# A change to a kernel

A Trainium2 kernel in raw Bass. Each change is traced through the code before it is run; then its result is given, and at the end why.

## The inputs

From the reference program:

~~~python
D_MODEL = 1024
BATCH = 1
SEQ = 1024
DEPTH = 1
D_MIX = D_MODEL
D_PLE = 256
DA = D_MIX // 2
HA = 4
DA_V = DA // HA
DA_QK = DA_V // 2
DB = D_MIX - DA
HB = 16
DB_H = DB // HB
D_IN = 3 * DA + 3 * DB
GRID_W = 64
WIN_R = 8
WIN_C = 16
Q_COLS = 16
K_COLS = 32
ROPE_THETA = 10000.0
EPS = 1e-6
Q_BLOCK = 128
NEG = -1e30
N_GROUPS = 4
EXPERTS_PER_GROUP = 8
N_EXPERTS = N_GROUPS * EXPERTS_PER_GROUP
TOP_K = 2
D_EXPERT = 512
MOE_BLOCK = 128
DEPTH_2 = 2
CHUNK = 64
D_MIX_2 = D_MODEL
D_RET = D_MIX_2 // 2
D_SB = D_MIX_2 - D_RET
RET_HEADS = 4
RET_HEAD_DIM = D_RET // RET_HEADS
SB_HEADS = 8
SB_HEAD_DIM = D_SB // SB_HEADS
ROPE_BASE = 10000.0
ADA_SCALE = 0.2
SPLIT_SIZES = [D_RET] * 4 + [D_SB] * 4
D_IN_2 = sum(SPLIT_SIZES)
_drawn_inputs = setup_inputs
def setup_inputs(seed=0):
    out = dict(first_inputs(seed))
    for name, value in second_inputs(seed + 1).items():
        if name != "x":
            out[name + "_2"] = value
    return out
def setup_inputs(seed=0):
    import zlib
    import numpy as np
    out = dict(_drawn_inputs(seed))
    spreads = {}
    factors = {'g_qa': 2.821,
     'g_ka': 2.707,
     'lam_q1': 2.734,
     'lam_k2': 6.045,
     'g_sub': 3.097,
     'g_qb': 8.0,
     'g_kb': 8.0,
     'rpb': 3.646,
     'g_ffn': 2.7,
     'g_plg': 8.0,
     'g_ple': 6.71,
     'norm_g_2': 8.0,
     'b_ada_2': 4.494,
     'final_g_2': 2.797}
    for name, (base, spread) in spreads.items():
        noise = np.random.default_rng([zlib.crc32(name.encode()), seed]).standard_normal(out[name].shape)
        drawn = base * np.exp(spread * noise) if base else spread * noise
        out[name] = __import__('jax').numpy.asarray(drawn.astype(out[name].dtype))
    for name, factor in factors.items():
        out[name] = (out[name] * factor).astype(out[name].dtype)
    return out
~~~

## The kernel

This version passes the check below. Parts that the changes do not touch are left out, as marked.

~~~python
import concourse.bass as bass
import numpy as np
from concourse import mybir
from contextlib import ExitStack
F = mybir.dt.float32
R = mybir.dt.float32r
BF = mybir.dt.bfloat16
I32 = mybir.dt.int32
ACT = mybir.ActivationFunctionType
ALU = mybir.AluOpType
X = mybir.AxisListType.X
P = 128
SEQ = 1024
DM = 1024
NT = SEQ // P
KT = DM // P
CH = 512
EPS = 1e-6
BIG = 1e30
class Scope:
# ... lines 21 to 27 left out
    def sb(self, name, shape, dt=F):
        return self.stack.enter_context(self.nc.sbuf_tensor(f"{self.tag}_{name}", shape, dt))
    def sem(self, name):
        self.handles.append(self.nc.alloc_semaphore(name=f"{self.tag}_{name}"))
        return self.handles[-1]
    def pool_sem(self, name):
        return self.nc.alloc_semaphore(name=f"{self.tag}_{name}")
    def sems(self, name, n):
        return [self.sem(f"{name}{i}") for i in range(n)]
# ... lines 37 to 42 left out
def load_early(engine, k, w, first):
    engine.dma_start(k.early[:], w[:, first * CH:(first + 1) * CH].rearrange("(k p) n -> p k n", p=P)).then_inc(k.early_loaded, 16)
    k.early_loads += 1
# ... lines 46 to 67 left out
        raw = [k.early, s.sb("raw", [P, KT, CH])]
# ... lines 69 to 71 left out
        psT = [k.ps[:, b:b + 2, :].rearrange("p b n -> p (b n)") for b in (0, 4)]
        x_loaded = s.pool_sems("x_loaded", 2)
        raw_loaded, stored, extra_loaded = (s.sems(n, 2) for n in ("raw_loaded", "stored", "extra_loaded"))
        rows_loaded, consts_loaded = s.sem("rows_loaded"), s.sem("consts_loaded")
# ... lines 76 to 80 left out
        rows, consts = [], []
# ... lines 82 to 173 left out
            def take(t, p):
                act.wait_ge(x_turned, t + 1)
                act.copy(xh[:, 0:NK, bass.ds(t * P, P)], psT[p][:, 0:NK * P].rearrange("p (k n) -> p k n", k=NK)).then_inc(x_hi, 1)
# ... lines 177 to 260 left out
            def take(t, p):
                dve.wait_ge(x_hi, t + 1)
                cols = bass.ds(t * P, P)
                dve.tensor_tensor(xl[:, 0:NK, cols], psT[p][:, 0:NK * P].rearrange("p (k n) -> p k n", k=NK),
                                  xh[:, 0:NK, cols].bitcast(F), ALU.subtract).then_inc(x_lo, 1)
# ... lines 266 to 368 left out
            def turn(t):
                p = t % 2
                if norm:
                    pe.wait_ge(x_ready, t + 1)
                else:
                    pe.wait_ge(x_loaded[p], 16 * (t // 2 + 1))
                if t >= 2:
                    pe.wait_ge(x_lo, t - 1)
                for kt in range(NK):
                    last = pe.transpose(psT[p][:, kt * P:(kt + 1) * P], x[p][:, kt * P:(kt + 1) * P], k.ident[:])
                last.then_inc(x_turned, 1)
# ... lines 380 to 408 left out
N_EXPERTS = N_GROUPS * PER_GROUP
BR = 96
# ... lines 411 to 414 left out
LAYERS = 2
D_PLE = 256
def router_phase(nc, k, src, gain, w_rg, w_re, consts, logit_fold, token_ids, p_src, w_ple, g_ple, ple):
    NL = N_GROUPS + N_EXPERTS
# ... lines 419 to 421 left out
    with ExitStack() as stack:
# ... lines 423 to 427 left out
        HALF = P // 2
        w_group, w_expert, wr = s.sb("w_group", [P, KT, N_GROUPS]), s.sb("w_expert", [P, KT, N_EXPERTS]), s.sb("wr", [P, KT, HALF])
        halves, fold = [s.sb(f"halves{p}", [P, P]) for p in range(2)], s.sb("fold", [P, NL])
# ... lines 431 to 451 left out
        blocks, upto, first = (s.sb(n, [P, N_EXPERTS]) for n in ("blocks", "upto", "first"))
# ... lines 453 to 456 left out
        psT = [k.ps[:, b:b + 2, :].rearrange("p b n -> p (b n)") for b in (0, 6)]
# ... lines 458 to 461 left out
        factor = [s.sb(f"factor{t}", [P, DM]) for t in range(NT)]
        w_p, gain_p = s.sb("w_p", [P, KP, DM]), s.sb("gain_p", [P, DM])
        p_ss, p_ms, p_sd, p_rs = (s.sb(n, [P, NT]) for n in ("p_ss", "p_ms", "p_sd", "p_rs"))
        psP = [k.ps[:, b, :] for b in (5, 2)]
# ... lines 466 to 471 left out
        consts_loaded, cleared, spare_written = (s.sem(n) for n in ("consts_loaded", "cleared", "spare_written"))
# ... lines 473 to 529 left out
            def take(t, p):
                act.wait_ge(x_turned, t + 1)
                if t >= 2:
                    act.wait_ge(halved, t - 1)
                act.copy(xt[p][:], psT[p]).then_inc(x_out, 1)
# ... lines 535 to 565 left out
            def turn(t):
                pe.wait_ge(x_ready, t + 1)
                if t >= 2:
                    pe.wait_ge(x_out, t - 1)
                for kt in range(KT):
                    last = pe.transpose(psT[t % 2][:, kt * P:(kt + 1) * P], x[t % XB][:, kt::KT], k.ident[:])
                last.then_inc(x_turned, 1)
# ... lines 573 to 737 left out
def expert_phase(nc, k, w1, w3, w2, h, after):
    HK = KT // 2
    YK = D_EXPERT // P
# ... lines 741 to 743 left out
    HM, YM = D_EXPERT // 4 * 3, DM // 4 * 3
    HQ, YQ = D_EXPERT // 4, DM // 4
    with ExitStack() as stack:
# ... lines 747 to 749 left out
        idx, row, idx_own, row_own, nothing = (s.sb(n, [BR, 3], I32) for n in ("idx", "row", "idx_own", "row_own", "nothing"))
# ... lines 751 to 912 left out
        def _(pe):
# ... lines 914 to 921 left out
            def up(n):
# ... lines 923 to 925 left out
                for j in range(4):
                    pe.wait_ge(h_loaded[j], 16 * (n + 1))
                    o = psH[j // 2]
                    for q in range(HK):
                        kt = (j % 2) * HK + q
                        first, end = kt == 0, kt == KT - 1
# ... lines 932 to 945 left out
            def down(n):
# ... lines 947 to 949 left out
                for j in range(2):
                    pe.wait_ge(y_loaded[j], 16 * (n + 1))
                    for i in range(HY):
                        q = j * HY + i
                        first, end = q == 0, q == YK - 1
                        for half in range(2):
                            cols = slice(0, CH) if half == 0 else slice(CH, YM)
# ... lines 957 to 973 left out
HA, DQK, DV = 4, 64, 128
LAM_INIT = 0.8 - 0.6
def diff_attention_phase(nc, k, proj, dst, lams, g_sub, rpb, c, w_ada, b_ada, norm_g, mod):
    TILES = HA * NT
    with ExitStack() as stack:
# ... lines 979 to 981 left out
        q_hi, q_lo, k_hi, k_lo = ([s.sb(f"{n}{b}", [P, SEQ], R) for b in range(2)] for n in ("q_hi", "q_lo", "k_hi", "k_lo"))
        TURN_AT = 2
# ... lines 984 to 988 left out
        neg_max = [s.sb(f"neg_max{c}", [P, 1]) for c in range(2)]
        total = [[s.sb(f"total{c}_{b}", [P, 1]) for b in range(2)] for c in range(2)]
# ... lines 991 to 997 left out
        psS = [k.ps[:, 2 * c:2 * c + 2, :].rearrange("p b n -> p (b n)") for c in range(2)]
        psT = [k.ps[:, 4 + i, :] for i in range(2)]
        psO = k.ps[:, 6, 0:DV]
        consts_loaded, loaded = s.sem("consts_loaded"), s.sems("loaded", 3)
        turned, taken, lowered = s.sem("turned"), s.sem("taken"), s.sem("lowered")
        scored, maxed, exped, inverted = (s.sems(n, 2) for n in ("scored", "maxed", "exped", "inverted"))
# ... lines 1004 to 1007 left out
        cleared, bias_laid, squared = s.sem("cleared"), s.pool_sem("bias_laid"), s.sem("squared")
        bias = s.sb("bias", [P, PAIRS, OFFS, GRID])
        rpb_sb = s.sb("rpb", [HB, OFFS * (2 * WIN_C - 1)])
        WB, GROUPS = 4, 4
        GP, SPAN = P // GROUPS, 3 * DM * LAYERS // HA
# ... lines 1013 to 1030 left out
        def _(sp):
# ... lines 1032 to 1046 left out
            for h in range(1, HA):
                first = [i * HA * DV + h * DV for i in range(3)]
# ... lines 1049 to 1065 left out
        def _(pool):
# ... lines 1067 to 1069 left out
            for g in range(GROUPS):
                part = slice(g * GP, (g + 1) * GP)
# ... lines 1072 to 1094 left out
        def _(pe):
# ... lines 1096 to 1103 left out
            def score(i):
                h, t = divmod(i, NT)
                if i > 0:
                    pe.wait_ge(exped[0], i)
                    pe.wait_ge(exped[1], i)
                if t == 0:
                    pe.wait_ge(lowered, 4 * (h + 1))
                for n in range(2):
                    for i_pass, (q, kk) in enumerate(((q_hi, k_hi), (q_lo, k_hi), (q_hi, k_lo))):
                        for c in range(2):
                            half = slice(c * DQK, (c + 1) * DQK)
                            last = pe.matmul(psS[c][:, n * CH:(n + 1) * CH], q[h % 2][half, t * P:(t + 1) * P],
                                             kk[h % 2][half, n * CH:(n + 1) * CH], start=(i_pass == 0), stop=(i_pass == 2))
                            if n == 1 and i_pass == 2:
                                last.then_inc(scored[c], 1)
            pe.wait_ge(c_done, 1)
            def turn(h, g):
                i, b = divmod(g, 2)
                pe.wait_ge(loaded[i], 16 * (h + 1))
                if g > 1 and h == 0:
                    pe.wait_ge(lowered, g - 1)
                for q in range(4):
                    last = pe.transpose(psT[b][:, q * P:(q + 1) * P], qk_raw[i][:, 4 * b + q, :], k.ident[:])
                last.then_inc(turned, 1)
# ... lines 1128 to 1161 left out
        def _(act):
            def exps(i, c):
                act.wait_ge(maxed[c], i + 1)
                if i > 1:
                    act.wait_ge(w_ready, i - 1)
                act.activation(e[c][i % 2][:], psS[c], ACT.Exp, bias=neg_max[c][:],
                               accum_out=total[c][i % 2][:]).then_inc(exped[c], 1)
# ... lines 1169 to 1183 left out
            act.activation(edots[:], dots[:], ACT.Exp).then_inc(edots_done, 1)
            def take_high(h, g):
                act.wait_ge(turned, 4 * h + g + 1)
                to = (q_hi, k_hi)[g // 2][h % 2][:, (g % 2) * CH:(g % 2 + 1) * CH]
                act.activation(to, psT[g % 2], ACT.Copy, scale=DQK ** -0.5 if g < 2 else 1.0).then_inc(taken, 1)
            for g in range(4):
                take_high(0, g)
            for i in range(2):
                for c in range(2):
                    exps(i, c)
            for i in range(TILES):
                h, t = divmod(i, NT)
                take_turned(i)
                if i + 2 < TILES:
                    for c in range(2):
                        exps(i + 2, c)
                take_rows(i, h, t)
                g = t - TURN_AT
                if h + 1 < HA and 0 <= g < 4:
                    take_high(h + 1, g)
                if t == NT - 1:
                    act.wait_ge(ada_used, KT * (h + 1))
                    act.copy(m_row[:, h, :], psM).then_inc(row_taken, 1)
# ... lines 1207 to 1210 left out
        def _(dve):
# ... lines 1212 to 1216 left out
            dve.wait_ge(consts_loaded, 16 * 5)
            for i in range(2):
                link(dve.tensor_tensor(prod[i][:], lam_b[2 * i][:], lam_b[2 * i + 1][:], ALU.mult))
                dve.tensor_reduce(dots[:, i:i + 1], prod[i][:], X, ALU.add).then_inc(dots_done, 1)
            link(dve.tensor_scalar(gs[:], gs[:], 1.0 - LAM_INIT, None, ALU.mult))
            dve.wait_ge(edots_done, 1)
            link(dve.tensor_tensor(neg_lam[:], edots[:, 1:2], edots[:, 0:1], ALU.subtract))
            link(dve.tensor_scalar(neg_lam[:], neg_lam[:], -LAM_INIT, None, ALU.add))
            def maxima(i):
                for c in range(2):
                    dve.wait_ge(scored[c], i + 1)
                    if i > 0:
                        dve.wait_ge(exped[c], i)
                    dve.tensor_reduce(neg_max[c][:], psS[c], X, ALU.max, negate=True).then_inc(maxed[c], 1)
            def combine(i, t):
                dve.wait_ge(exped[1], i + 1)
                dve.wait_ge(exped[0], i + 1)
                if i > 0:
                    dve.wait_ge(w_turned, 2 * i)
                dve.reciprocal(inv_1[:], total[1][t % 2][:]).then_inc(inverted[1], 1)
                dve.wait_ge(inverted[1], i + 1)
                dve.scalar_tensor_tensor(out=coef[:], in0=inv_1[:], scalar=total[0][t % 2][:], in1=neg_lam[:],
                                         op0=ALU.mult, op1=ALU.mult).then_inc(coef_done, 1)
                dve.wait_ge(coef_done, i + 1)
                dve.scalar_tensor_tensor(out=w[:], in0=e[1][t % 2][:], scalar=coef[:], in1=e[0][t % 2][:],
                                         op0=ALU.mult, op1=ALU.add).then_inc(w_ready, 1)
            def invert(i, t):
                if i > 1:
                    dve.wait_ge(o_out, i - 1)
                dve.reciprocal(inv[t % 2][:], total[0][t % 2][:]).then_inc(inverted[0], 1)
            def squares(i, h, t):
# ... lines 1248 to 1250 left out
                o = o_all[:, t, bass.ds(h * DV, DV)]
                dve.tensor_tensor(junk[:], o, o, ALU.mult).then_inc(squared, 1)
                dve.wait_ge(squared, i + 1)
                dve.tensor_reduce(sq[:, i:i + 1], junk[:], X, ALU.add).then_inc(sq_done, 1)
            def take_low(h, g):
                dve.wait_ge(taken, 4 * h + g + 1)
                cols = slice((g % 2) * CH, (g % 2 + 1) * CH)
                dve.scalar_tensor_tensor(out=(q_lo, k_lo)[g // 2][h % 2][:, cols], in0=psT[g % 2],
                                         scalar=DQK ** -0.5 if g < 2 else 1.0,
                                         in1=(q_hi, k_hi)[g // 2][h % 2][:, cols].bitcast(F),
                                         op0=ALU.mult, op1=ALU.subtract).then_inc(lowered, 1)
            for g in range(4):
                take_low(0, g)
            maxima(0)
            for i in range(TILES):
                h, t = divmod(i, NT)
# ... lines 1267 to 1270 left out
                g = t - TURN_AT - 1
                if h + 1 < HA and 0 <= g < 4:
                    take_low(h + 1, g)
                if i >= 2:
                    squares(i - 2, (i - 2) // NT, (i - 2) % NT)
            for i in range(TILES - 2, TILES):
                squares(i, i // NT, i % NT)
            dve.wait_ge(sq_done, TILES)
            dve.tensor_scalar(ms[:], sq[:], 1.0 / DV, EPS, ALU.mult, ALU.add).then_inc(ms_done, 1)
            dve.wait_ge(sd_done, 1)
            link(dve.reciprocal(rs[:], sd[:]))
            for t in range(NT):
                for h in range(HA):
                    o = o_all[:, t, h * DV:(h + 1) * DV]
                    i = NT * h + t
                    dve.scalar_tensor_tensor(out=o, in0=o, scalar=rs[:, i:i + 1], in1=gs[:],
                                             op0=ALU.mult, op1=ALU.mult).then_inc(final, 1)
HB, DB_H, GRID, ROWS, WIN_R, WIN_C = 16, 32, 64, 16, 8, 16
OFFS = 2 * WIN_R - 1
PAIRS = HB // 2
QUADS = HB // 4
def lay_bias(pool, k, bias, rpb_sb, rpb, cleared, laid):
    pool.memset(bias[:], BIG).then_inc(cleared, 1)
    pool.dma_start(rpb_sb[:], rpb.rearrange("h r w -> h (r w)")).then_inc(laid, 16)
    pool.wait_ge(laid, 16)
    pool.tensor_scalar(rpb_sb[:], rpb_sb[:], -1.0, None, ALU.mult).then_inc(cleared, 1)
    pool.wait_ge(cleared, 2)
    pool.dma_start(k.neg_rpb.rearrange("h r w -> h (r w)"), rpb_sb[:]).then_inc(laid, 16)
    pool.wait_ge(laid, 32)
    pool.dma_start(k.bias_rows, bias[:]).then_inc(laid, 16)
    pool.wait_ge(laid, 48)
    src = k.neg_rpb.rearrange("(p h) r w -> h p r w", h=2)
    def one(c, first, off):
        for h in range(2):
            pool.dma_start(k.bias_rows[bass.ds(c + h * GRID, 1), :, :, bass.ds(first, WIN_C)],
                           src[h:h + 1, :, :, bass.ds(off, WIN_C)]).then_inc(laid, 16)
    half = WIN_C // 2
    last = GRID - WIN_C
    with pool.Fori(0, half) as c:
        one(c, 0, WIN_C - 1 - c)
    with pool.Fori(half, last + half) as c:
        one(c, c - half, half - 1)
    with pool.Fori(last + half, GRID) as c:
        one(c, last, last - c + WIN_C - 1)
    pool.wait_ge(laid, 16 * (2 * GRID + 3))
def neighbourhood_phase(nc, k, proj, consts, after):
    Q0, K0, V0 = 3 * 512, 4 * 512, 5 * 512
# ... lines 1318 to 1329 stand in the diff
        spread = [s.sb(f"spread{a}", [P, QC]) for a in range(2)]
        inv_T = [s.sb(f"inv_T{a}", [P, GRID]) for a in range(2)]
        neg_max = [[s.sb(f"neg_max{a}{b}", [P, 1]) for b in range(2)] for a in range(2)]
        total = [s.sb(f"total{a}", [P, 2]) for a in range(2)]
        inv = [s.sb(f"inv{a}", [P, 2]) for a in range(2)]
        own = s.sb("own", [P, QC])
        fold = s.sb("fold", [P, GRID])
        spare = s.sb("spare", [P, 3])
# ... lines 1338 to 1345 stand in the diff
            "multiplied", "inverted", "spread_done", "factor_out", "row_out"))
        block = s.block()
        def first_row(r):
            return min(max(r - WIN_R // 2, 0), ROWS - WIN_R)
        @block.sync
        def _(sp):
            sp.dma_start(own[:], consts[:, 0:QC]).then_inc(consts_loaded, 16)
            sp.dma_start(fold[:], consts[:, QC:QC + GRID]).then_inc(consts_loaded, 16)
# ... lines 1354 to 1539 stand in the diff
    with ExitStack() as stack:
        s = Scope(nc, tag, stack)
        raw = [[s.sb(f"raw{i}{p}", [P, NT, DR]) for i in range(2)] for p in range(2)]
        v, g = s.sb("v", [P, NT, RET]), s.sb("g", [P, NT, RET])
        qT, kT, kd, nrm = ([s.sb(f"{n}{p}", [P, SEQ]) for p in range(2)] for n in ("qT", "kT", "kd", "nrm"))
        qTd, sm, state = ([s.sb(f"{n}{p}", [P, SEQ]) for p in range(2)] for n in ("qTd", "sm", "state"))
        stats, moments = ([s.sb(f"{n}{p}", [P, NT, w]) for p in range(2)] for n, w in (("stats", 6), ("moments", 2)))
        ms, sd, rs, shift = ([s.sb(f"{n}{p}", [P, NT]) for p in range(2)] for n in ("ms", "sd", "rs", "shift"))
        y = s.sb("y", [P, NT, RET])
        dec = s.sb("dec", [P, HR, P])
        q_dec = s.sb("q_dec", [P, HR, P])
        k_dec, t_dec = s.sb("k_dec", [P, HR]), s.sb("t_dec", [P, HR])
        psT = [k.ps[:, i, :] for i in range(2)]
        psKV = k.ps[:, 4:6, :].rearrange("p b n -> p (b n)")
        psX = [k.ps[:, b:b + 2, :].rearrange("p b n -> p (b n)") for b in (2, 6)]
        loaded = [s.sems(f"loaded{p}", 2) for p in range(2)]
        v_loaded, g_loaded, consts_loaded, stored = (s.sem(n) for n in ("v_loaded", "g_loaded", "consts_loaded", "stored"))
        turned, taken, kd_done, scored, kv_done, qd_done, sm_done, state_done, product = (s.sem(n) for n in (
            "turned", "taken", "kd_done", "scored", "kv_done", "qd_done", "sm_done", "state_done", "product"))
        stats_done, moments_done, ms_done, rooted, inverted, shifted, normed, y_done = (s.sem(n) for n in (
            "stats_done", "moments_done", "ms_done", "rooted", "inverted", "shifted", "normed", "y_done"))
        PARTS = [(h, 0, NT) for h in range(HR - 1)] + [(HR - 1, 0, NT // 2), (HR - 1, NT // 2, NT)]
        block = s.block()
        def part(ap):
            return ap.rearrange("(t p) d -> p t d", p=P)
        def tile(t):
            return slice(t * P, (t + 1) * P)
        @block.sync
        def _(sp):
            def load(h):
                for i in range(2):
                    first = h * DR + i * RET
                    sp.dma_start(raw[h % 2][i][:], part(proj[:, first:first + DR])).then_inc(loaded[h % 2][i], 16)
            load(0)
            sp.dma_start(dec[:], decay).then_inc(consts_loaded, 16)
            sp.dma_start(k_dec[:], k_decay).then_inc(consts_loaded, 16)
            sp.dma_start(t_dec[:], tile_decay).then_inc(consts_loaded, 16)
            sp.dma_start(q_dec[:].rearrange("p h n -> p (h n)"), row_to_all(q_decay, HR * P)).then_inc(consts_loaded, 16)
            sp.dma_start(v[:], part(proj[:, 2 * RET:3 * RET])).then_inc(v_loaded, 16)
            load(1)
            sp.dma_start(g[:], part(proj[:, 3 * RET:4 * RET])).then_inc(g_loaded, 16)
# ... lines 1581 to 1583 left out
            for u, (h, a, b) in enumerate(PARTS):
                sp.wait_ge(y_done, u + 1)
                sp.dma_start(part(dst[:, h * DR:(h + 1) * DR])[:, a:b, :], y[:, a:b, h * DR:(h + 1) * DR]).then_inc(stored, 16)
            sp.wait_ge(stored, 16 * len(PARTS))
        @block.tensor
        def _(pe):
            def turn(h):
                for i in range(2):
                    pe.wait_ge(loaded[h % 2][i], 16 * (h // 2 + 1))
                    for b in range(2):
                        if 4 * h + 2 * i + b >= 2:
                            pe.wait_ge(taken, 4 * h + 2 * i + b - 1)
                        for n in range(4):
                            last = pe.transpose(psT[b][:, n * P:(n + 1) * P], raw[h % 2][i][:, 4 * b + n, :], k.ident[:])
                        last.then_inc(turned, 1)
            def score(h):
                p, ch = h % 2, slice(h * DR, (h + 1) * DR)
                pe.wait_ge(taken, 4 * h + 4)
                if h >= 2:
                    pe.wait_ge(normed, h - 1)
                for t in range(NT):
                    last = pe.matmul(psX[p][:, tile(t)], kT[p][:, tile(t)], qT[p][:, tile(t)], start=True, stop=True)
                    if t % 4 == 3:
                        last.then_inc(scored, 1)
                if h == 0:
                    pe.wait_ge(v_loaded, 16)
                pe.wait_ge(kd_done, h + 1)
                if h >= 1:
                    pe.wait_ge(state_done, (NT - 1) * h)
                for t in range(NT - 1):
                    pe.matmul(psKV[:, tile(t)], kd[p][:, tile(t)], v[:, t, ch], start=True, stop=True).then_inc(kv_done, 1)
            def output(h):
                p, ch = h % 2, slice(h * DR, (h + 1) * DR)
# ... lines 1617 to 1625 left out
            turn(0)
            score(0)
            turn(1)
            score(1)
            for h in range(HR):
                output(h)
                if h + 2 < HR:
                    turn(h + 2)
                if h == 1:
                    score(2)
                    score(3)
        @block.scalar
        def _(act):
            def take(h):
                p = h % 2
                for i in range(4):
                    act.wait_ge(turned, 4 * h + i + 1)
                    if h >= 2 and i == 0:
                        act.wait_ge(scored, 2 * (h - 1))
                        act.wait_ge(qd_done, h - 1)
                    act.copy((qT, kT)[i // 2][p][:, (i % 2) * CH:(i % 2 + 1) * CH], psT[i % 2]).then_inc(taken, 1)
                if h >= 2:
                    act.wait_ge(kv_done, (NT - 1) * (h - 1))
                act.activation(kd[p][:], raw[p][1][:].rearrange("p t d -> p (t d)"), ACT.Copy, scale=k_dec[:, h:h + 1]).then_inc(kd_done, 1)
            def normalise(u, h, a, b):
# ... lines 1651 to 1656 left out
                for t in range(a, b):
                    last = act.activation(nrm[p][:, tile(t)], psX[p][:, tile(t)], ACT.Identity, scale=rs[p][:, t:t + 1],
                                          bias=shift[p][:, t:t + 1])
                last.then_inc(normed, 1)
            act.preload_act_table(ACT.Sqrt)
            act.wait_ge(consts_loaded, 16 * 4)
            take(0)
            take(1)
            for u, (h, a, b) in enumerate(PARTS):
                if a == 0 and h + 2 < HR:
                    take(h + 2)
                normalise(u, h, a, b)
        @block.vector
        def _(dve):
            def decayed(h):
# ... lines 1672 to 1680 left out
                for b in range(2):
                    cols = slice(b * CH, (b + 1) * CH)
# ... lines 1683 to 1730 left out
HS, DS = 8, 64
Z_TOP = 40.0
def stick_breaking_phase(nc, k, tag, proj, dst, consts, after):
    S0, SB, Y0 = 4 * HR * DR, HS * DS, HR * DR
    UNITS = [(pair, half, s) for pair in range(HS // 2) for half in (1, 0) for s in range(4 * half + 3, -1, -1)]
    N = len(UNITS)
    PER = N // (HS // 2)
    with ExitStack() as stack:
        s_ = Scope(nc, tag, stack)
        raw = [s_.sb(f"raw{i}", [P, NT, 2 * DS]) for i in range(2)]
        v, g = s_.sb("v", [P, NT, SB]), s_.sb("g", [P, NT, SB])
        q_hi, q_lo, k_hi, k_lo = ([s_.sb(f"{n}{p}", [P, SEQ], R) for p in range(2)] for n in ("q_hi", "q_lo", "k_hi", "k_lo"))
# ... lines 1743 to 1750 left out
        psT = k.ps[:, 4:6, :]
        psO = k.ps[:, 6, :]
        psM = k.ps[:, 7, :]
        loaded, v_loaded, g_loaded, con_loaded, stored = s_.sems("loaded", 2), s_.sem("v_loaded"), s_.sem("g_loaded"), s_.sem("con_loaded"), s_.sem("stored")
        con_done, turned, taken, lowered, scored, copied, capped, exped, logged, softed = (s_.sem(n) for n in (
# ... lines 1756 to 1759 left out
        def part(ap):
            return ap.rearrange("(t p) d -> p t d", p=P)
        def off(n):
            return max(P * UNITS[n][2] - CH * UNITS[n][1], 0)
        def cols(n):
            return slice(off(n), CH)
        def first(n):
# ... lines 1767 to 1773 left out
        def misc(n):
            pair, place = n // PER, n % PER
# ... lines 1776 to 1796 left out
        def _(sp):
# ... lines 1798 to 1809 left out
            for i in range(HS):
                pair, half = i // 2, 1 - i % 2
# ... lines 1812 to 1819 left out
        def _(pe):
            def turn(pair, group, bank):
                i, b = (1 - group // 2), 1 - group % 2
                pe.wait_ge(loaded[i], 16 * (pair + 1))
                for t in range(4):
                    end = pe.transpose(bank[:, t * P:(t + 1) * P], raw[i][:, 4 * b + t, :], k.ident[:])
                end.then_inc(turned, 1)
            def score(n):
                pair, half, s = UNITS[n]
                p = pair % 2
                pe.wait_ge(lowered, 4 * (pair + 1))
                if n >= 2:
                    pe.wait_ge(copied, n - 1)
                qs, ks = slice(CH * half + off(n), CH * (half + 1)), slice(s * P, (s + 1) * P)
                diagonal = s >= 4 * half
                for i, (kk, qq) in enumerate(((k_hi, q_hi), (k_lo, q_hi), (k_hi, q_lo))):
                    for a in range(2):
                        head = slice(a * DS, (a + 1) * DS)
                        end = pe.matmul(psZ[n % 2][:, a, cols(n)], kk[p][head, ks], qq[p][head, qs],
                                        start=(i == 0), stop=(i == 2 and not diagonal))
                if diagonal:
                    for a in range(2):
                        end = pe.matmul(psZ[n % 2][:, a, off(n):off(n) + P], ident_r[:], mask_r[:], start=False, stop=True)
                end.then_inc(scored, 1)
# ... lines 1844 to 1864 left out
            def multiply(n):
                pair, half, s = UNITS[n]
# ... lines 1867 to 1876 left out
            def rows(i):
# ... lines 1878 to 1903 left out
        def _(act):
            def take(pair, group, bank):
                to, b = (k_hi, q_hi)[group // 2][pair % 2], 1 - group % 2
                act.wait_ge(turned, 4 * pair + group + 1)
                if pair >= 2:
                    act.wait_ge(scored, PER * (pair - 1))
                act.activation(to[:, b * CH:(b + 1) * CH], bank, ACT.Copy,
                               scale=1.0 if group < 2 else DS ** -0.5).then_inc(taken, 1)
# ... lines 1912 to 1967 left out
        def _(dve):
# ... lines 1969 to 2001 left out
            def rows(i):
                pair, half = i // 2, 1 - i % 2
# ... lines 2004 to 2034 left out
        loaded, gain_loaded = s.sems("loaded", NT), s.sem("gain_loaded")
        squared, meaned, rooted, inverted, ready, stored = (s.sem(n) for n in (
            "squared", "meaned", "rooted", "inverted", "ready", "stored"))
# ... lines 2038 to 2069 left out
def build(nc, a, out):
    with ExitStack() as stack:
        k = Shared()
        k.ps = stack.enter_context(nc.psum_tensor("ps", [P, 8, CH], F))
        k.early, k.early_loads = stack.enter_context(nc.sbuf_tensor("early", [P, KT, CH], F)), 0
        k.early_loaded = stack.enter_context(nc.semaphore("early_loaded"))
        k.ident = stack.enter_context(nc.sbuf_tensor("ident", [P, P], F))
# ... lines 2077 to 2083 left out
        k.bias_rows = scratch("bias_rows", [P, PAIRS, OFFS, GRID])
        k.neg_rpb = scratch("neg_rpb", [HB, OFFS, 2 * WIN_C - 1])
        proj, att, h3, h4, h5 = (scratch(n, [SEQ, w]) for n, w in (
            ("proj", 6 * CH), ("att", DM), ("h3", DM), ("h4", DM), ("h5", DM)))
# ... lines 2088 to 2101 left out
        diff_attention_phase(nc, k, proj, att, [a[n][0] for n in ("lam_q1", "lam_k1", "lam_q2", "lam_k2")],
                             a["g_sub"][0], a["rpb"][0], a["c_2"][0], a["w_ada_2"], a["b_ada_2"], a["norm_g_2"], mod)
        with ExitStack() as mixer:
            k.att_T = mixer.enter_context(nc.sbuf_tensor("att_T", [P, QUADS, SEQ], F))
# ... lines 2106 to 2165 left out
~~~

## The check

Each version is built for the chip and then run in the instruction-level simulator with its race detector on. The run must end, and the outputs must be finite and agree with the reference within bounds. A version can fail by a data race, a semaphore race, a deadlock, NaN or inf, wrong values, a read of memory that it has not written, or a refusal by the build. The simulator fills memory that was never written with NaN and refuses most reads of bytes that still belong to an earlier tile.

## Change 1, to the kernel above

~~~diff
--- before.py
+++ after.py
@@ -1318,12 +1318,15 @@
     QC = 4 * DB_H
     with ExitStack() as stack:
         s = Scope(nc, "na", stack)
-        bias = s.sb("bias", [P, 2, OFFS, GRID])
+        STEPS, PIECES, TURN_AT = QUADS * ROWS, 8, 4
+        PC = SEQ * 2 // PIECES
+        PR = PC // GRID
+        bias = [s.sb(f"bias{i}", [P, 2, OFFS, GRID]) for i in range(2)]
         raw = [s.sb(f"raw{i}", [P, NT, QC]) for i in range(2)]
-        v_even = s.sb("v_even", [P, NT, QC])
-        v_odd = s.sb("v_odd", [P, NT - 1, QC])
-        q_hi, q_lo = (s.sb(n, [P, ROWS, 4, GRID], R) for n in ("q_hi", "q_lo"))
-        k_hi, k_lo = s.sb("k_hi", [P, SEQ], R), s.sb("k_lo", [P, SEQ], R)
+        v_even = [s.sb(f"v_even{i}", [P, NT, QC]) for i in range(2)]
+        v_odd = [s.sb(f"v_odd{i}", [P, NT - 1, QC]) for i in range(2)]
+        q_hi, q_lo = ([s.sb(f"{n}{i}", [P, ROWS, 4, GRID], R) for i in range(2)] for n in ("q_hi", "q_lo"))
+        k_hi, k_lo = ([s.sb(f"{n}{i}", [P, SEQ], R) for i in range(2)] for n in ("k_hi", "k_lo"))
         sc = [[s.sb(f"sc{a}{b}", [P, CH]) for b in range(2)] for a in range(2)]
         e = [[s.sb(f"e{a}{b}", [P, CH]) for b in range(2)] for a in range(2)]
         eT = [s.sb(f"eT{b}", [P, CH]) for b in range(2)]
@@ -1338,8 +1341,9 @@
         psS = [[k.ps[:, 2 * a + b, :] for b in range(2)] for a in range(2)]
         psT = [k.ps[:, 4 + b, :] for b in range(2)]
         psO, psR = ([k.ps[:, 6 + a, i * GRID:(i + 1) * GRID] for a in range(2)] for i in range(2))
+        psP = [k.ps[:, 6 + a, P:P + PC] for a in range(2)]
         consts_loaded, loaded = s.sem("consts_loaded"), s.sems("loaded", 4)
-        spared, lowered = s.sem("spared"), s.sem("lowered")
+        spared, lowered, low_cleared = s.sem("spared"), s.sem("lowered"), s.sem("low_cleared")
         cleared, turned, taken, bias_loaded = (s.sem(n) for n in ("cleared", "turned", "taken", "bias_loaded"))
         scored, biased, exped, e_turned, eT_ready = (s.sem(n) for n in ("scored", "biased", "exped", "e_turned", "eT_ready"))
         multiplied, inverted, spread_done, factor_out, row_out = (s.sem(n) for n in (
@@ -1354,186 +1358,206 @@
             def load_qk(first):
                 for i in range(2):
                     sp.dma_start(raw[i][:], proj[:, bass.ds(first[i], QC)].rearrange("(t p) d -> p t d", p=P)).then_inc(loaded[i], 16)
-            def load_bias(pair):
-                sp.dma_start(bias[:], k.bias_rows[:, bass.ds(pair, 2), :, :]).then_inc(bias_loaded, 16)
-            def load_v(first):
-                sp.dma_start(v_even[:], proj[:, bass.ds(first[2], QC)].rearrange("(t p) d -> p t d", p=P)).then_inc(loaded[2], 16)
-                sp.dma_start(v_odd[:], proj[GRID:SEQ - GRID, bass.ds(first[2], QC)].rearrange("(t p) d -> p t d", p=P)
+            def load_bias(q):
+                sp.dma_start(bias[q % 2][:], k.bias_rows[:, 2 * q:2 * q + 2, :, :]).then_inc(bias_loaded, 16)
+            def load_v(q):
+                own_v = slice(V0 + q * QC, V0 + (q + 1) * QC)
+                sp.dma_start(v_even[q % 2][:], proj[:, own_v].rearrange("(t p) d -> p t d", p=P)).then_inc(loaded[2], 16)
+                sp.dma_start(v_odd[q % 2][:], proj[GRID:SEQ - GRID, own_v].rearrange("(t p) d -> p t d", p=P)
                              ).then_inc(loaded[3], 16)
-            load_qk([Q0, K0, V0])
-            load_bias(0)
-            load_v([Q0, K0, V0])
-            load_early(sp, k, *after)
-            with sp.Fori(1, QUADS) as q:
-                first = [sp.snap(c0 + q * QC) for c0 in (Q0, K0, V0)]
-                pair = sp.snap(2 * q)
-                sp.wait_ge(turned, 4 * q)
-                load_qk(first)
-                sp.wait_ge(biased, 2 * ROWS * q)
-                load_bias(pair)
-                sp.wait_ge(multiplied, ROWS * q)
-                load_v(first)
+            for q in range(QUADS):
+                if q > 0:
+                    sp.wait_ge(turned, PIECES * q)
+                load_qk([Q0 + q * QC, K0 + q * QC])
+                if q > 1:
+                    sp.wait_ge(biased, 2 * ROWS * (q - 1))
+                load_bias(q)
+                if q > 1:
+                    sp.wait_ge(multiplied, ROWS * (q - 1))
+                load_v(q)
+                if q == 1:
+                    load_early(sp, k, *after)
         @block.gpsimd
         def _(pool):
-            pool.memset(q_hi[:].bitcast(F), 0.0).then_inc(cleared, 1)
+            for part in (q_hi[0], q_hi[1], q_lo[1]):
+                pool.memset(part[:].bitcast(F), 0.0).then_inc(cleared, 1)
         @block.tensor
         def _(pe):
-            def score(g, r):
+            def score(g):
+                q, r = divmod(g, ROWS)
                 a = r % 2
-                if r >= 2:
+                if g >= 2:
                     pe.wait_ge(biased, 2 * (g - 1))
-                else:
-                    pe.wait_ge(biased, 2 * (g - r))
+                if r == 0:
+                    pe.wait_ge(lowered, PIECES * (q + 1))
                 for i_pass, (qq, kk) in enumerate(((q_hi, k_hi), (q_lo, k_hi), (q_hi, k_lo))):
                     for b in range(2):
                         two = slice(b * 2 * DB_H, (b + 1) * 2 * DB_H)
-                        last = pe.matmul(psS[a][b], qq[two, r, 2 * b:2 * b + 2, :].rearrange("p h c -> p (h c)"),
-                                         kk[two, first_row(r) * GRID:first_row(r) * GRID + CH],
+                        last = pe.matmul(psS[a][b], qq[q % 2][two, r, 2 * b:2 * b + 2, :].rearrange("p h c -> p (h c)"),
+                                         kk[q % 2][two, first_row(r) * GRID:first_row(r) * GRID + CH],
                                          start=(i_pass == 0), stop=(i_pass == 2))
                 last.then_inc(scored, 1)
+            def turn(q, j):
+                i, m = divmod(j, PIECES // 2)
+                if m == 0:
+                    pe.wait_ge(loaded[i], 16 * (q + 1))
+                if PIECES * q + j > 1:
+                    pe.wait_ge(lowered, PIECES * q + j - 1)
+                for n in range(2):
+                    last = pe.transpose(psP[j % 2][:, n * P:(n + 1) * P], raw[i][:, 2 * m + n, :], k.ident[:])
+                last.then_inc(turned, 1)
             pe.wait_ge(consts_loaded, 32)
-            with pe.Fori(0, QUADS) as q:
-                for i in range(2):
-                    pe.wait_ge(loaded[i], 16 * (q + 1))
-                    for b in range(2):
-                        pe.wait_ge(eT_ready, 2 * ROWS * q)
-                        pe.wait_ge(lowered, 4 * q + 2 * i)
-                        for n in range(4):
-                            last = pe.transpose(psT[b][:, n * P:(n + 1) * P], raw[i][:, 4 * b + n, :], k.ident[:])
-                        last.then_inc(turned, 1)
-                pe.wait_ge(lowered, 4 * q + 4)
-                pe.wait_ge(loaded[2], 16 * (q + 1))
-                pe.wait_ge(loaded[3], 16 * (q + 1))
-                g0 = pe.snap(ROWS * q)
-                score(g0, 0)
-                score(g0 + 1, 1)
-                for r in range(ROWS):
-                    g, a = g0 + r, r % 2
-                    for b in range(2):
-                        pe.wait_ge(exped, 2 * g + b + 1)
-                        for n in range(4):
-                            last = pe.transpose(psT[b][:, n * P:(n + 1) * P], e[a][b][:, n * P:(n + 1) * P], k.ident[:])
-                        last.then_inc(e_turned, 1)
-                    if r + 2 < ROWS:
-                        score(g + 2, r + 2)
-                    if r >= 2:
-                        pe.wait_ge(row_out, g - 1)
-                    else:
-                        pe.wait_ge(row_out, g - r)
-                    pe.wait_ge(eT_ready, 2 * g + 2)
+            for j in range(PIECES):
+                turn(0, j)
+            score(0)
+            score(1)
+            for g in range(STEPS):
+                q, r = divmod(g, ROWS)
+                a = r % 2
+                for b in range(2):
+                    pe.wait_ge(exped, 2 * g + b + 1)
                     for n in range(4):
-                        row = first_row(r) + 2 * n
-                        vv = (v_even if row % 2 == 0 else v_odd)
-                        for h in range(4):
-                            part = slice(h * DB_H, (h + 1) * DB_H)
-                            pe.matmul(psO[a][part, :], vv[:, row // 2, part],
-                                      eT[h // 2][:, n * P + h % 2 * GRID:n * P + (h % 2 + 1) * GRID], start=(n == 0), stop=(n == 3))
-                    pe.wait_ge(spread_done, g + 1)
-                    pe.matmul(psR[a], spread[a][:], fold[:], start=True, stop=True).then_inc(multiplied, 1)
+                        last = pe.transpose(psT[b][:, n * P:(n + 1) * P], e[a][b][:, n * P:(n + 1) * P], k.ident[:])
+                    last.then_inc(e_turned, 1)
+                if g + 2 < STEPS:
+                    score(g + 2)
+                if g >= 2:
+                    pe.wait_ge(row_out, g - 1)
+                if r == 0:
+                    pe.wait_ge(loaded[2], 16 * (q + 1))
+                    pe.wait_ge(loaded[3], 16 * (q + 1))
+                pe.wait_ge(eT_ready, 2 * g + 2)
+                for n in range(4):
+                    row = first_row(r) + 2 * n
+                    vv = (v_even if row % 2 == 0 else v_odd)[q % 2]
+                    for h in range(4):
+                        part = slice(h * DB_H, (h + 1) * DB_H)
+                        pe.matmul(psO[a][part, :], vv[:, row // 2, part],
+                                  eT[h // 2][:, n * P + h % 2 * GRID:n * P + (h % 2 + 1) * GRID], start=(n == 0), stop=(n == 3))
+                pe.wait_ge(spread_done, g + 1)
+                pe.matmul(psR[a], spread[a][:], fold[:], start=True, stop=True).then_inc(multiplied, 1)
+                if q + 1 < QUADS and 0 <= r - TURN_AT < PIECES:
+                    turn(q + 1, r - TURN_AT)
         @block.scalar
         def _(act):
             act.preload_act_table(ACT.Exp)
-            with act.Fori(0, QUADS) as q:
-                g0 = act.snap(ROWS * q)
+            def take_high(q, j):
+                i, m = divmod(j, PIECES // 2)
+                act.wait_ge(turned, PIECES * q + j + 1)
+                if j == 0 and q < 2:
+                    act.wait_ge(cleared, 1 + 2 * q)
+                if i == 1:
+                    act.copy(k_hi[q % 2][:, m * PC:(m + 1) * PC], psP[j % 2]).then_inc(taken, 1)
+                    return
+                for h in range(4):
+                    part = slice(h * DB_H, (h + 1) * DB_H)
+                    last = act.activation(q_hi[q % 2][part, m * PR:(m + 1) * PR, h, :], psP[j % 2][part, :].rearrange("p (r c) -> p r c", c=GRID),
+                                          ACT.Copy, scale=-(DB_H ** -0.5))
+                last.then_inc(taken, 1)
+            def exps(g):
+                a = g % 2
+                if g > 1:
+                    act.wait_ge(inverted, g - 1)
                 for b in range(2):
-                    act.wait_ge(turned, 4 * q + b + 1)
-                    if b == 0:
-                        act.wait_ge(cleared, 2)
-                    for h in range(4):
-                        part = slice(h * DB_H, (h + 1) * DB_H)
-                        last = act.activation(q_hi[part, 8 * b:8 * b + 8, h, :], psT[b][part, :].rearrange("p (r c) -> p r c", c=GRID),
-                                              ACT.Copy, scale=-(DB_H ** -0.5))
-                    last.then_inc(taken, 1)
-                for b in range(2):
-                    act.wait_ge(turned, 4 * q + b + 3)
-                    act.copy(k_hi[:, b * CH:(b + 1) * CH], psT[b]).then_inc(taken, 1)
-                def exps(g, a, before):
-                    act.wait_ge(inverted, before)
-                    for b in range(2):
-                        act.wait_ge(biased, 2 * g + b + 1)
-                        act.activation(e[a][b][:], sc[a][b][:], ACT.Exp, scale=-1.0, bias=neg_max[a][b][:],
-                                       accum_out=total[a][:, b:b + 1]).then_inc(exped, 1)
-                def take(g):
-                    act.wait_ge(e_turned, 2 * g + 1)
+                    act.wait_ge(biased, 2 * g + b + 1)
+                    act.activation(e[a][b][:], sc[a][b][:], ACT.Exp, scale=-1.0, bias=neg_max[a][b][:],
+                                   accum_out=total[a][:, b:b + 1]).then_inc(exped, 1)
+            def take(g):
+                act.wait_ge(e_turned, 2 * g + 1)
+                if g > 0:
                     act.wait_ge(multiplied, g)
-                    act.copy(eT[0][:], psT[0]).then_inc(eT_ready, 1)
-                def factor(g, r, a):
-                    act.wait_ge(multiplied, g + 1)
-                    act.wait_ge(row_out, g - 1 if r >= 2 else g - r)
-                    act.copy(inv_T[a][:], psR[a]).then_inc(factor_out, 1)
-                exps(g0, 0, g0)
-                for r in range(ROWS):
-                    g, a = g0 + r, r % 2
-                    take(g)
-                    if r >= 1:
-                        factor(g - 1, r - 1, 1 - a)
-                    if r + 1 < ROWS:
-                        exps(g + 1, 1 - a, g)
-                factor(g0 + ROWS - 1, ROWS - 1, 1)
+                act.copy(eT[0][:], psT[0]).then_inc(eT_ready, 1)
+            def factor(g):
+                act.wait_ge(multiplied, g + 1)
+                if g > 1:
+                    act.wait_ge(row_out, g - 1)
+                act.copy(inv_T[g % 2][:], psR[g % 2]).then_inc(factor_out, 1)
+            for j in range(PIECES):
+                take_high(0, j)
+            exps(0)
+            for g in range(STEPS):
+                q, r = divmod(g, ROWS)
+                take(g)
+                if g >= 1:
+                    factor(g - 1)
+                if g + 1 < STEPS:
+                    exps(g + 1)
+                if q + 1 < QUADS and 0 <= r - TURN_AT - 1 < PIECES:
+                    take_high(q + 1, r - TURN_AT - 1)
+            factor(STEPS - 1)
         @block.vector
         def _(dve):
-            def add_bias(g, a, off):
+            def off(r):
+                return first_row(r) - r + WIN_R - 1
+            def add_bias(g):
+                a, off_g = g % 2, off(g % ROWS)
                 for b in range(2):
-                    nb = bias[:, b, off:off + WIN_R, :].rearrange("p r c -> p (r c)")
+                    nb = bias[g // ROWS % 2][:, b, off_g:off_g + WIN_R, :].rearrange("p r c -> p (r c)")
                     dve.tensor_tensor_reduce(sc[a][b][:], psS[a][b], nb, 1.0, BIG, ALU.add, ALU.min,
                                              neg_max[a][b][:]).then_inc(biased, 1)
             def take(g):
                 dve.wait_ge(e_turned, 2 * g + 2)
                 dve.wait_ge(eT_ready, 2 * g + 1)
                 dve.tensor_copy(eT[1][:], psT[1]).then_inc(eT_ready, 1)
-            def spread_of(g, r, a):
+            def spread_of(g):
+                a = g % 2
                 dve.wait_ge(exped, 2 * g + 2)
                 dve.reciprocal(inv[a][:], total[a][:]).then_inc(inverted, 1)
                 dve.wait_ge(inverted, g + 1)
-                dve.wait_ge(multiplied, g - 1 if r >= 2 else g - r)
+                if g >= 2:
+                    dve.wait_ge(multiplied, g - 1)
                 dve.tensor_tensor(spread[a][:].rearrange("p (b c) -> p b c", b=2), own[:].rearrange("p (b c) -> p b c", b=2),
                                   inv[a][:].rearrange("p (b o) -> p b o", o=1).to_broadcast([P, 2, 2 * DB_H]),
                                   ALU.mult).then_inc(spread_done, 1)
             def clear_spare(col):
                 dve.memset(spare[:, col:col + 1], 0.0).then_inc(spared, 1)
-            def out_of(g, r, a):
+            def out_of(g):
+                q, r = divmod(g, ROWS)
                 dve.wait_ge(factor_out, g + 1)
-                dve.tensor_tensor(k.att_T[:, bass.ds(q, 1), r * GRID:(r + 1) * GRID].rearrange("p o n -> p (o n)"), psO[a], inv_T[a][:],
+                dve.tensor_tensor(k.att_T[:, q, r * GRID:(r + 1) * GRID], psO[g % 2], inv_T[g % 2][:],
                                   ALU.mult).then_inc(row_out, 1)
-            dve.memset(q_lo[:].bitcast(F), 0.0).then_inc(cleared, 1)
+            def take_low(q, j):
+                i, m = divmod(j, PIECES // 2)
+                dve.wait_ge(taken, PIECES * q + j + 1)
+                if i == 1:
+                    cols = slice(m * PC, (m + 1) * PC)
+                    dve.tensor_tensor(k_lo[q % 2][:, cols], psP[j % 2], k_hi[q % 2][:, cols].bitcast(F), ALU.subtract).then_inc(lowered, 1)
+                    return
+                for h in range(4):
+                    part, rows = slice(h * DB_H, (h + 1) * DB_H), slice(m * PR, (m + 1) * PR)
+                    last = dve.scalar_tensor_tensor(out=q_lo[q % 2][part, rows, h, :], in0=psP[j % 2][part, :].rearrange("p (r c) -> p r c", c=GRID),
+                                                    scalar=-(DB_H ** -0.5), in1=q_hi[q % 2][part, rows, h, :].bitcast(F),
+                                                    op0=ALU.mult, op1=ALU.subtract)
+                last.then_inc(lowered, 1)
+            dve.memset(q_lo[0][:].bitcast(F), 0.0).then_inc(low_cleared, 1)
             dve.wait_ge(consts_loaded, 32)
-            with dve.Fori(0, QUADS) as q:
-                g0 = dve.snap(ROWS * q)
-                for b in range(2):
-                    dve.wait_ge(taken, 4 * q + b + 1)
-                    for h in range(4):
-                        part = slice(h * DB_H, (h + 1) * DB_H)
-                        last = dve.scalar_tensor_tensor(out=q_lo[part, 8 * b:8 * b + 8, h, :], in0=psT[b][part, :].rearrange("p (r c) -> p r c", c=GRID),
-                                                        scalar=-(DB_H ** -0.5), in1=q_hi[part, 8 * b:8 * b + 8, h, :].bitcast(F),
-                                                        op0=ALU.mult, op1=ALU.subtract)
-                    last.then_inc(lowered, 1)
-                for b in range(2):
-                    dve.wait_ge(taken, 4 * q + b + 3)
-                    cols = slice(b * CH, (b + 1) * CH)
-                    dve.tensor_tensor(k_lo[:, cols], psT[b], k_hi[:, cols].bitcast(F), ALU.subtract).then_inc(lowered, 1)
-                dve.wait_ge(bias_loaded, 16 * (q + 1))
-                def off(r):
-                    return first_row(r) - r + WIN_R - 1
-                dve.wait_ge(spared, 3 * q)
-                dve.wait_ge(scored, g0 + 1)
-                clear_spare(0)
-                add_bias(g0, 0, off(0))
-                dve.wait_ge(scored, g0 + 2)
-                clear_spare(1)
-                add_bias(g0 + 1, 1, off(1))
-                for r in range(ROWS):
-                    g, a = g0 + r, r % 2
-                    spread_of(g, r, a)
-                    take(g)
-                    if r + 2 < ROWS:
-                        dve.wait_ge(scored, g + 3)
-                    if r >= 1:
-                        out_of(g - 1, r - 1, 1 - a)
-                    else:
-                        clear_spare(2)
-                    if r + 2 < ROWS:
-                        add_bias(g + 2, a, off(r + 2))
-                out_of(g0 + ROWS - 1, ROWS - 1, 1)
+            dve.wait_ge(low_cleared, 1)
+            for j in range(PIECES):
+                take_low(0, j)
+            dve.wait_ge(bias_loaded, 16)
+            dve.wait_ge(scored, 1)
+            clear_spare(0)
+            add_bias(0)
+            dve.wait_ge(scored, 2)
+            clear_spare(1)
+            add_bias(1)
+            for g in range(STEPS):
+                q, r = divmod(g, ROWS)
+                spread_of(g)
+                take(g)
+                if g + 2 < STEPS:
+                    dve.wait_ge(scored, g + 3)
+                    if r == ROWS - 2:
+                        dve.wait_ge(bias_loaded, 16 * (q + 2))
+                if g >= 1:
+                    out_of(g - 1)
+                else:
+                    clear_spare(2)
+                if g + 2 < STEPS:
+                    add_bias(g + 2)
+                if q + 1 < QUADS and 0 <= r - TURN_AT - 1 < PIECES:
+                    take_low(q + 1, r - TURN_AT - 1)
+            out_of(STEPS - 1)
 HR, DR = 4, 128
 def retention_phase(nc, k, tag, proj, dst, decay, q_decay, k_decay, tile_decay):
     RET = HR * DR
~~~

### Trace

1. The diff, hunk by hunk.
- Setup: `bias`, `v_even`, `v_odd`, `q_hi`, `q_lo`, `k_hi`, `k_lo` become pairs indexed by `q % 2`; `STEPS`=64, `PIECES`=8, `PC`=256, `PR`=4.
- PSUM and semaphores: `psP` is columns 128..383 of banks 6 and 7; `low_cleared` is new.
- SP: the Fori becomes a Python loop; waits on `biased` and `multiplied` only for `q > 1`; `load_early` moves to q=1.
- Pool: three memsets on `cleared`.
- PE: `turn` is cut into 8 pieces per quad, with quad q+1 turned inside quad q.
- ACT: `take_high` in pieces, one flat loop of 64 steps.
- DVE: `take_low` in pieces, flat loop, `bias_loaded` waited once per quad.

2. Space. The growth per partition is bias 7680 + v 7680 + q 32768 + k 8192 = 56320 B. The phase's printed tiles come to about 143.6 kB; with `early` 16384, `att_T` 16384 and `ident` 512 that is about 177 kB against about 208 KiB. Some allocations in `build` are left out, so no exact total can be formed; nothing shows an overflow.

3. Clears. Pool clears `q_hi[0]`, `q_hi[1]`, `q_lo[1]` in that order. `act.wait_ge(cleared, 1 + 2 * q)` asks for 1 at quad 0 and 3 at quad 1. DVE clears `q_lo[0]` and waits `low_cleared` 1 itself. `q_lo[1]` is first written by `take_low(1, 0)`, behind `taken`, behind `cleared` 3. Quads 2 and 3 rewrite the same diagonal blocks, so the zeros elsewhere survive. Both halves are initialised.

4. Piece shapes. `turn` transposes two 128-wide tiles into 256 columns. Four query rows of 64 columns make 256, so `m * PR:(m + 1) * PR` matches `p (r c)`; `m` runs 0..3 for Q and again for K, covering 16 rows and 1024 keys. The fp32 transpose stays inside one bank. These close.

5. Do the turned pieces clash with `psO`/`psR` in banks 6 and 7? At step g (r=4..11), `turn(q + 1, r - TURN_AT)` has j%2 = r%2 = a, so it writes bank 6+a just after `psR[a]` raised `multiplied` to g+1. `factor(g)` then reads `psR[a]`. However, ACT runs `take(g + 1)` before `factor(g)`, and that waits `e_turned` 2g+3, raised by PE after the turn. The Trainium skill's TensorE page says matmuls complete in program order, so the turn is finished first. `out_of(g)` waits `factor_out` g+1, which follows that. `row_out` g-1 covers the earlier reader `out_of(g-2)`. The PE side closes.

6. Reuse of `psP`. `turn` waits `lowered` 8q+j-1, so piece j-2 is consumed. PE's `psO` write two steps later in the same bank waits `eT_ready`, raised by `take(g + 2)`, after `take_high` and `take_low` of the piece on their in-order queues. The group flags do not mix, because the turn comes after the `psO` group has ended.

7. ACT against DVE in one bank: at step g+1, `take_high` of piece r-4 reads bank 6+a, and `out_of(g)` reads `psO[a]` there too. ACT's path to it is `factor(g)`, then `exps(g + 2)`, which waits only `inverted` and `biased` from earlier DVE work. `out_of(g)` also waits `scored` g+4 first. Nothing orders these two reads. The PSUM page counts reads against reads in one bank and quadrant as a collision, so this is a possible conflict that depends on timing; the bytes are disjoint.

8. Scores and waits. `score(g)` waits `biased` 2(g-1), that is `add_bias(g-2)`, the last reader of `psS[a]`. `score(16)` is issued at step 14 and waits `lowered` 16; the last piece is turned at r=11, and taken and lowered at r=12. `take_high(2, 0)` overwrites `q_hi[0]`, last read by `score(15)` at PE step 13, ahead of the turn at step 20. No cycle appears: SP's second Q/K load needs `turned` 8, which needs only the first load. At the end, `factor(63)` and `out_of(63)` have their counts. No deadlock.

9. Now the DMA semaphores. For `loaded[0]` and `loaded[1]`, the load of quad 1 follows `turned` 8, which lies behind PE's waits for 16 on both. One transfer per semaphore is in flight. Closed.

10. `bias_loaded`: SP issues `load_bias(0)` at q=0 and `load_bias(1)` at q=1; the wait `if q > 1: sp.wait_ge(biased, ...)` is skipped for q=1. Is load 0 known to be complete when load 1 is issued? The only wait between them is `sp.wait_ge(turned, PIECES * q)`, 8. Its chain is `loaded[0]`, `loaded[1]`, `consts_loaded`, `cleared`, `low_cleared`, `taken`, `lowered`; nothing in it waits on `bias_loaded`. So both transfers may be in flight, each adding 16 to one semaphore.

11. The consumer is `dve.wait_ge(bias_loaded, 16)` before `add_bias(0)`, which reads `bias[0]`. The DMA page states that a transfer's engines post separately, that completion is not FIFO per issuing engine, and that two transfers in flight on one semaphore can satisfy the threshold with a mix of their increments. So 16 can be met while part of `bias[0]` has not landed. The separate buffers do not help, because the count does not name the transfer. The removed loop had `sp.wait_ge(biased, 2 * ROWS * q)` before every later load, which put the earlier DVE wait in between.

12. The same holds for `loaded[2]` and `loaded[3]`. `load_v(0)` and `load_v(1)` are separated only by `turned` 8, since `multiplied` is waited only for q>1. PE's wait for 16 at g=0 comes after `score(0)`, not before `turned` 8. Thus V of quad 0 can be read on increments of quad 1's transfer.

13. Later trips: at q=2, `biased` 32 is reached at `add_bias(15)`, DVE step 13, before DVE waits `bias_loaded` 32 at step 14. Load 2 can therefore overlap load 1, with the same ambiguity. Likewise `multiplied` 16 precedes PE's wait for `loaded[2]` 32.

14. Weighing. The unordered shared semaphores of steps 10 to 13 are in the program on every schedule and are met first, at `bias_loaded` 16 and `loaded[2]`/`loaded[3]` 16. The read-against-read bank overlap of step 7 arises later and only by timing. Space, zeroing, transposes and progress close. The forecast is a semaphore race: a wait that increments of two different transfers can meet.

Verdict before the run: it fails with a semaphore race (chance of passing: 9 in 100).

### Result

The version failed with a semaphore race.

~~~text
SemaphoreRace: SP (I-4791) increments semaphore 115:na_bias_loaded from 16 to 32 and is not ordered after DVE (I-8147)'s wait for it >= 16, which can be met by SP (I-4785) (incremented it to 16) and also by this update: on hardware the wait may pass after either.
~~~

## Trying a fix

Steps 10 to 13 found this fault. SP's I-4785 and I-4791 are the loads of `bias[0]` and `bias[1]`, raising `na_bias_loaded` to 16 and 32 around DVE I-8147's wait for 16. A semaphore per buffer names the transfer and keeps the prefetch; `loaded[2]` and `loaded[3]` need the same.

~~~diff
--- before.py
+++ after.py
@@ -1343,7 +1343,8 @@
         psO, psR = ([k.ps[:, 6 + a, i * GRID:(i + 1) * GRID] for a in range(2)] for i in range(2))
         psP = [k.ps[:, 6 + a, P:P + PC] for a in range(2)]
-        consts_loaded, loaded = s.sem("consts_loaded"), s.sems("loaded", 4)
+        consts_loaded, loaded = s.sem("consts_loaded"), s.sems("loaded", 6)
         spared, lowered, low_cleared = s.sem("spared"), s.sem("lowered"), s.sem("low_cleared")
-        cleared, turned, taken, bias_loaded = (s.sem(n) for n in ("cleared", "turned", "taken", "bias_loaded"))
+        cleared, turned, taken = (s.sem(n) for n in ("cleared", "turned", "taken"))
+        bias_loaded = s.sems("bias_loaded", 2)
         scored, biased, exped, e_turned, eT_ready = (s.sem(n) for n in ("scored", "biased", "exped", "e_turned", "eT_ready"))
         multiplied, inverted, spread_done, factor_out, row_out = (s.sem(n) for n in (
@@ -1360,10 +1361,10 @@
                     sp.dma_start(raw[i][:], proj[:, bass.ds(first[i], QC)].rearrange("(t p) d -> p t d", p=P)).then_inc(loaded[i], 16)
             def load_bias(q):
-                sp.dma_start(bias[q % 2][:], k.bias_rows[:, 2 * q:2 * q + 2, :, :]).then_inc(bias_loaded, 16)
+                sp.dma_start(bias[q % 2][:], k.bias_rows[:, 2 * q:2 * q + 2, :, :]).then_inc(bias_loaded[q % 2], 16)
             def load_v(q):
                 own_v = slice(V0 + q * QC, V0 + (q + 1) * QC)
-                sp.dma_start(v_even[q % 2][:], proj[:, own_v].rearrange("(t p) d -> p t d", p=P)).then_inc(loaded[2], 16)
+                sp.dma_start(v_even[q % 2][:], proj[:, own_v].rearrange("(t p) d -> p t d", p=P)).then_inc(loaded[2 + 2 * (q % 2)], 16)
                 sp.dma_start(v_odd[q % 2][:], proj[GRID:SEQ - GRID, own_v].rearrange("(t p) d -> p t d", p=P)
-                             ).then_inc(loaded[3], 16)
+                             ).then_inc(loaded[3 + 2 * (q % 2)], 16)
             for q in range(QUADS):
                 if q > 0:
@@ -1425,6 +1426,6 @@
                     pe.wait_ge(row_out, g - 1)
                 if r == 0:
-                    pe.wait_ge(loaded[2], 16 * (q + 1))
-                    pe.wait_ge(loaded[3], 16 * (q + 1))
+                    pe.wait_ge(loaded[2 + 2 * (q % 2)], 16 * (q // 2 + 1))
+                    pe.wait_ge(loaded[3 + 2 * (q % 2)], 16 * (q // 2 + 1))
                 pe.wait_ge(eT_ready, 2 * g + 2)
                 for n in range(4):
@@ -1535,5 +1536,5 @@
             for j in range(PIECES):
                 take_low(0, j)
-            dve.wait_ge(bias_loaded, 16)
+            dve.wait_ge(bias_loaded[0], 16)
             dve.wait_ge(scored, 1)
             clear_spare(0)
@@ -1549,5 +1550,5 @@
                     dve.wait_ge(scored, g + 3)
                     if r == ROWS - 2:
-                        dve.wait_ge(bias_loaded, 16 * (q + 2))
+                        dve.wait_ge(bias_loaded[(q + 1) % 2], 16 * ((q + 1) // 2 + 1))
                 if g >= 1:
                     out_of(g - 1)
~~~

Each parity now counts 16, then 32. Its second bias load follows `biased` 32 or 64, behind DVE's wait for its first; `multiplied` 16 or 32 does the same for V. Neither transfer can meet the other parity's wait. Three more semaphores add a small allocation risk. Left-out lines and the read overlap of step 7, which the first fault may hide, remain the larger doubts, but the other printed reuse waits close. Chance of passing: 87 in 100.

The patched version failed with a data race.

~~~text
PsumBankConflict: PSUM bank conflict (core 0): DVE READ(ps) and the earlier Activation READ(ps) both use PSUM bank 6, partitions 0-31, and nothing orders them: the earlier instruction is Activation instruction #413 and engine DVE is only synchronized with Activation instructions through #410. Two engines may not access one 2048-byte PSUM bank within the same 32-partition quadrant at the same time, reads included and whether or not their bytes overlap (here partitions 0-31 on Activation and 0-127 on DVE): the bank is one single-ported RAM per partition and the hardware does not arbitrate. On trn2 the NEFF runs to completion and NRT reports TRAINIUM_NC_ERROR_TYPE_PSUM_COLLISION (NRT_EXEC_COMPLETED_WITH_ERR, code 1004), a colliding read can return corrupted data and a colliding Activation or DVE write is mostly dropped; measured for every pairing of a PE write, an Activation read or write and a DVE read or write in one block, clean across quadrants and across banks. Order the two with a semaphore wait, or put them on different banks. (neuron-cc's scheduler fences such pairs, in a pass c
~~~

### A second try, on top of the first

The first patch's fault is gone; the PSUM conflict that it hid now shows. The printed message is cut after its stated remedies. DVE's READ of bank 6 conflicts with Activation #413; DVE is synchronized only through #410. With even `g - 1` and `r` from 5, ACT runs `factor(g - 1)`, two activations in `exps(g + 1)`, then `take_high`. Thus #410 is likely `factor`, and #413 the first head's read, partitions 0-31. `out_of(g - 1)` waits only `factor_out` g and reads the same bank's `psO`; moving pieces into `psP` set this off. Bank 7 has the same gap. ACT must wait `row_out` g before `take_high`, also for K pieces. That one place covers both banks; `take_low` already follows `taken`. No spare bank is needed.

~~~diff
--- before.py
+++ after.py
@@ -1485,4 +1485,5 @@
                     exps(g + 1)
                 if q + 1 < QUADS and 0 <= r - TURN_AT - 1 < PIECES:
+                    act.wait_ge(row_out, g)
                     take_high(q + 1, r - TURN_AT - 1)
             factor(STEPS - 1)
~~~

`out_of(g - 1)` raises `row_out` to g, so its read ends before `take_high`, in both banks. The new wait risks a deadlock, but that DVE row needs only `factor(g - 1)`, `take(g)`, `exps(g)` and `score(g + 2)`, none behind the waiting piece. PE's next write to the bank waits `eT_ready` from both engines after their piece reads. Another hidden fault remains possible in left-out lines, but the printed bank and count chains close. Chance of passing: 90 in 100.

The patched version passed the check.

The run confirms both repairs; it was not made on a chip. The patch cures the faults, giving up the overlap of ACT's piece read with `out_of(g - 1)` in both banks. "ACT must wait `row_out` g" is too strong: `out_of` could wait `taken` instead. No run tested the V hunks alone.

## Why change 1 failed

By the Trainium skill's DMA page, two transfers in flight on one semaphore can fill a count together, so 16 names neither. The removed loop kept them apart: `biased` 32q put DVE's wait before each later bias load, `multiplied` 16q PE's before V.

By its PSUM page, two engines may not access one bank and quadrant at once, reads included. Earlier the turned pieces lay in `psT`, away from `psO`.

On a chip, the shared count can let stale data be read: the DMA page reports it observed on trn2. How often this kernel would meet it is not run.

The trace in hindsight. Steps 10 and 11 decided the first run, and they hold. Steps 12 and 13 name further pairs that the run, stopped at its first fault, did not report; the patched version gives each buffer its own semaphore. Step 7 named the bank overlap that the second run reported. Step 14 set it behind the semaphores, and they did hide it; but the check reports a missing order on any timing. Step 2 left the allocations in `build` open; the passing run, with the same tiles, settles that they fit.

To carry over. When a single buffer becomes a pair and the load of the second slot loses its wait for the first slot's consumer, check that both loads do not raise one semaphore; give each slot its own, or order the second load after the wait on the first or after the increments which that wait counts. When data moves into spare columns of a PSUM bank, order the accesses of any two engines to one bank and 32-partition quadrant, reads included.
